# A change to a kernel

A Trainium2 kernel in Tile for eight cores. Each change is traced through the code before it is run; then its result is given, and at the end why.

## The inputs

From the reference program:

~~~python
D_MODEL = 1024
BATCH = 1
SEQ = 1024
DEPTH = 1
D_MIX = D_MODEL
RWKV_WIDTH = D_MIX // 2
RWKV_HEAD = 64
RWKV_HEADS = RWKV_WIDTH // RWKV_HEAD
GMLP_WIDTH = D_MIX - RWKV_WIDTH
GMLP_GROUPS = 8
GMLP_GROUP_DIM = GMLP_WIDTH // GMLP_GROUPS
CHUNK = 128
DECAY_LORA = 64
AAA_LORA = 64
GATE_LORA = 128
D_FF = 2816
RMS_EPS = 1e-6
GN_EPS = 64e-5
LN_EPS = 1e-5
FFN_RES_SCALE = 0.5
D_SHIFT = 3 * RWKV_WIDTH + DECAY_LORA + AAA_LORA + GATE_LORA
D_IN = D_SHIFT + 2 * GMLP_WIDTH
kernel_name = "hymba_rwkv7_gmlp_macaron"
_first_inputs = setup_float32
_narrow_inputs = setup_float32
~~~

The reference program's inputs, by name, type and shape, before any split over the cores:

~~~text
x: bfloat16 [1, 1024, 1024]
ffn1_norm: bfloat16 [1, 1024]
ffn1_w1: bfloat16 [1, 1024, 2816]
ffn1_w3: bfloat16 [1, 1024, 2816]
ffn1_w2: bfloat16 [1, 2816, 1024]
mix_norm: bfloat16 [1, 1024]
w_in: bfloat16 [1, 1024, 2816]
mu_shift: bfloat16 [1, 1792]
w0: bfloat16 [1, 512]
w_lora_up: bfloat16 [1, 64, 512]
a0: bfloat16 [1, 512]
a_lora_up: bfloat16 [1, 64, 512]
g_lora_up: bfloat16 [1, 128, 512]
k_k: bfloat16 [1, 512]
k_a: bfloat16 [1, 512]
r_k: bfloat16 [1, 8, 64]
gn_w: bfloat16 [1, 512]
gn_b: bfloat16 [1, 512]
sgu_ln_g: bfloat16 [1, 512]
sgu_ln_b: bfloat16 [1, 512]
sgu_w: bfloat16 [1, 8, 128, 128]
sgu_b: bfloat16 [1, 8, 128]
w_out: bfloat16 [1, 1024, 1024]
ffn2_norm: bfloat16 [1, 1024]
ffn2_w1: bfloat16 [1, 1024, 2816]
ffn2_w3: bfloat16 [1, 1024, 2816]
ffn2_w2: bfloat16 [1, 2816, 1024]
final_norm: bfloat16 [1024]
~~~

## The kernel

This version passes the check below. Parts that the changes do not touch are left out, as marked.

~~~python
from concourse import mybir
import concourse.bass as bass
import concourse.tile as tile
from concourse.replica_groups import get_cc_xor_peer_info
BF = mybir.dt.bfloat16
F32 = mybir.dt.float32
U16 = mybir.dt.uint16
ACT = mybir.ActivationFunctionType
ALU = mybir.AluOpType
AX = mybir.AxisListType.X
M8 = ("core_a", "core_b", "hbm")
GROUPS = [list(range(8))]
# ... lines 13 to 33 left out
def bc(ap, n):
    return ap.unsqueeze(1).broadcast_to([ap.shape[0], n, ap.shape[1]])
def bl(ap, n):
    return ap.unsqueeze(2).broadcast_to([ap.shape[0], ap.shape[1], n])
def kernel(tc, ins, outs):
    nc = tc.nc
    V, S, G, T, D = nc.vector, nc.scalar, nc.gpsimd, nc.tensor, nc.sync
    pid = D.partition_id()
    from contextlib import ExitStack
    with ExitStack() as es:
# ... lines 44 to 47 left out
        def bank(dt=F32):
            return pp.tile([128, 512 if dt == F32 else 1024], dt, name="bank", tag="bank")
        SYNC = mybir.DependencyInfo(mybir.DependencyClass.Sync, mybir.DependencyReason.DATA)
        xin = ins["x"][0]
        n1c = cp.tile([128, 8], BF, name="n1c")
        with nc.allow_non_contiguous_dma(reason="small"):
            D.dma_start(out=n1c[:], in_=ins["ffn1_norm"][0].rearrange("(k p) -> p k", p=128))
# ... lines 55 to 58 left out
        def load_ffn(n, after=None):
            class Q:
                def dma_start(self, **k):
                    i = nc.sync.dma_start(**k)
                    if after is not None:
                        tc.add_manual_dep(i.ins, after, SYNC, reason="after the exchanges")
# ... lines 65 to 68 left out
            s1 = ins[f"ffn{n}_w1"][0].rearrange("(k p) f -> p k f", p=128)
            s3 = ins[f"ffn{n}_w3"][0].rearrange("(k p) f -> p k f", p=128)
            cut = (0, 1, 2, 4, 6, 8) if n == 1 else (0, 8)
            for k0, k1 in zip(cut, cut[1:]):
                D.dma_start(out=w1[:, k0:k1, :], in_=s1[:, k0:k1, :])
                D.dma_start(out=w3[:, k0:k1, :], in_=s3[:, k0:k1, :])
# ... lines 75 to 77 left out
            D.dma_start(out=w2[:, 0:2, :], in_=ins[f"ffn{n}_w2"][0][0:256, :].rearrange("(k p) f -> p k f", p=128))
            D.dma_start(out=w2[0:96, 2, :], in_=ins[f"ffn{n}_w2"][0][256:352, :])
# ... lines 80 to 89 left out
        wsrc = ins["w_in"][0].rearrange("(k p) f -> p k f", p=128)
        mixg = cp.tile([128, 1024], BF, name="mixg")
        D.dma_start(out=mixg[:], in_=ins["mix_norm"][0:1, :].broadcast_to([128, 1024]))
        for a in range(0, 8, 2):
            D.dma_start(out=win[:, a:a + 2, :], in_=wsrc[:, a:a + 2, 0:1792])
        wba = wp.tile([128, 8, 672], BF, name="wba")
        hv = cp.tile([128, 10, 64], BF, name="hv")
        W0, A0, KK, KA, RK, GW, GB, MU = 0, 1, 2, 3, 4, 5, 6, 7
        for i, nm in enumerate(("w0", "a0", "k_k", "k_a", "r_k", "gn_w", "gn_b")):
            s = ins[nm][0] if nm == "r_k" else ins[nm]
            D.dma_start(out=hv[:, i, :], in_=s[0:1, :].broadcast_to([128, 64]))
        mus = ins["mu_shift"][0:1, 0:1536].rearrange("o (i h j) -> o i h j", i=3, h=8)
# ... lines 102 to 104 left out
        with nc.allow_non_contiguous_dma(reason="small"):
            D.dma_start(out=mul[:], in_=ins["mu_shift"][0, 1536:1792].rearrange("(k p) -> p k", p=128))
        wup = cp.tile([128, 128], BF, name="wup")
        G.memset(wup[:], 0.0)
        D.dma_start(out=wup[0:64, 0:64], in_=ins["w_lora_up"][0])
        D.dma_start(out=wup[64:128, 64:128], in_=ins["a_lora_up"][0])
        gup = cp.tile([128, 64], BF, name="gup")
        D.dma_start(out=gup[:], in_=ins["g_lora_up"][0])
        D.dma_start(out=wba[:], in_=wsrc[:, :, 1792:2464])
# ... lines 114 to 116 left out
        def late_loads(after):
            for i in (D.dma_start(out=wout[:], in_=ins["w_out"][0].rearrange("(k p) f -> p k f", p=128)),
                      D.dma_start(out=n2g[:], in_=ins["ffn2_norm"][0:1, :].broadcast_to([128, 1024])),
                      D.dma_start(out=fng[:], in_=ins["final_norm"][:].unsqueeze(0).broadcast_to([128, 1024]))):
                tc.add_manual_dep(i.ins, after, SYNC, reason="after the exchanges")
        lng = cp.tile([128, 512], BF, name="lng")
        D.dma_start(out=lng[:], in_=ins["sgu_ln_g"][0:1, :].broadcast_to([128, 512]))
        lnb = cp.tile([128, 512], BF, name="lnb")
        D.dma_start(out=lnb[:], in_=ins["sgu_ln_b"][0:1, :].broadcast_to([128, 512]))
        wsg = ap.tile([128, 8, 128], BF, name="wsg")
        D.dma_start(out=wsg[:], in_=ins["sgu_w"][0].rearrange("g t s -> t g s"))
        sgb8 = cp.tile([8, 128], BF, name="sgb8")
        D.dma_start(out=sgb8[:], in_=ins["sgu_b"][0])
        guph = cp.tile([128, 64], BF, name="guph")
        def sel(t, pat, cm, base, op, fill, src=None):
            G.affine_select(out=t, in_=src if src is not None else t, pattern=pat, compare_op=op, fill=fill, base=base, channel_multiplier=cm)
# ... lines 133 to 135 left out
        epsc = cp.tile([128, 4], F32, name="epsc")
        for i, e in enumerate((1e-6, 1e-5, 64e-5, 0.0)):
            V.memset(epsc[:, i:i + 1], e)
# ... lines 139 to 146 left out
        class Act:
            def _note(self, i):
                if acts["set"] is not None:
                    tc.add_manual_dep(i.ins, acts["set"], NOSYNC, reason="order")
                acts["prev"].append(i.ins.name)
                return i
            def activation(self, *a, **k):
                return self._note(nc.scalar.activation(*a, **k))
            def copy(self, *a, **k):
                return self._note(nc.scalar.copy(*a, **k))
            def mul(self, *a, **k):
                return self._note(nc.scalar.mul(*a, **k))
        S = Act()
        def act_set(name):
            p = nc.scalar.preload_act_table_set(name)
            for q in acts["prev"]:
                tc.add_manual_dep(p.ins, q, NOSYNC, reason="order")
            if not acts["prev"] and acts["set"] is not None:
                tc.add_manual_dep(p.ins, acts["set"], NOSYNC, reason="order")
            acts["prev"], acts["set"] = [], p.ins.name
        LNEXP, SILU, GELU = "natural_log_exp_and_others", "silu_and_others", "gelu_and_others"
        hT = [[ap.tile([128, 512], BF, name=f"hT{f}_{h}", tag=f"hT{f}_{h}") for h in range(2)] for f in range(3)]
        def up_wide(fw, rhs, th, mid=None):
            us = [(bank(), bank()) for _ in FT]
            for k in range(8):
                if mid is not None:
# ... lines 173 to 177 left out
        def up_one(fw, rhs, th, f):
            fo, fn = FT[f]
            u1, u3 = bank(), bank()
# ... lines 181 to 186 left out
        mark = {}
        def ffn_down_rs(w2):
# ... lines 189 to 194 left out
            with tc.collective(replica_groups=GROUPS, shared_outs=recv, sems=3) as cc:
                for q, (co, cw) in enumerate(PIECES):
                    for tt in range(8):
                        ps = bank()
# ... lines 199 to 203 left out
                        else:
                            mark["cast"] = V.tensor_scalar(part[q][:, tt, :], ps[:, 0:cw], 0.5, None, ALU.mult).ins.name
                    inc = cc.remote_dma_broadcast_einops(recv[q], part[q], remote_sem=cc.sems[q], rearrange="R p S f -> S p R f")
                    cc.wait_inc(cc.sems[q], inc, acquire=[recv[q]])
        def rms_scale(ss, n):
            rs = ap.tile([128, n], F32, name="rs", tag=f"rs{n}", bufs=2)
            S.activation(rs[:], ss, ACT.Ln, bias=epsc[:, 0:1])
            S.activation(rs[:], rs[:], ACT.Exp, scale=-0.5)
# ... lines 212 to 215 left out
        def stage1(h, kss):
            for ks in kss:
                bs = {k2: bank(BF) for k2 in ks}
                for i in range(4):
                    for k2 in ks:
                        for kk in range(2):
                            T.transpose(bs[k2][:, kk * 512 + i * 128: kk * 512 + (i + 1) * 128], xr[h * 4 + i][:, (k2 * 2 + kk) * 128:(k2 * 2 + kk + 1) * 128], idn[:])
                for k2 in ks:
                    for kk in range(2):
                        V.tensor_scalar(xT[h][:, k2 * 2 + kk, :], bs[k2][:, kk * 512:(kk + 1) * 512], n1f[:, k2 * 2 + kk:k2 * 2 + kk + 1], None, ALU.mult)
        def stage1_sq(h):
            ss = ap.tile([128, 4], F32, name="ss", tag="ss", bufs=2)
            for i in range(4):
                jk = ap.tile([128, 1024], BF, name="junk", tag="junk", bufs=2)
                S.activation(jk[:], xr[h * 4 + i], ACT.Square, scale=1.0 / 32, accum_out=ss[:, i:i + 1])
            return rms_scale(ss[:], 4)
        def stage1b(h, rs):
# ... lines 233 to 235 left out
            b = bank()
# ... lines 237 to 245 left out
        r1 = lambda k, th: xT[th][:, k, :]
        with tc.manual_schedule(engines={ET.PE, ET.Activation, ET.DVE}):
            act_set(LNEXP)
            wz = bank()
# ... lines 250 to 262 left out
            us = up_wide(f1, r1, 0, mid)
            stage1b(1, s1_)
            pend = list(us)
            for f in range(3):
                gated1(*pend.pop(0))
                pend.append(up_one(f1, r1, 1, f))
            for u in pend:
                gated1(*u)
        wbb = wp.tile([128, 8, 352], BF, name="wbb", tag="w1")
        D.dma_start(out=wbb[:], in_=wsrc[:, :, 2464:2816])
        ffn_down_rs(f1[2])
        act_set(LNEXP)
        def reduce_recv(q, res):
            b = bank()
# ... lines 277 to 281 left out
        def normed(src, pieces, gain, out, keep=None):
            ss = ap.tile([128, len(pieces)], F32, name="ss2", tag=f"ss2{len(pieces)}", bufs=2)
            xg = ap.tile([128, 1024], F32, name="xg", tag="xg")
            for q, (co, cw) in enumerate(pieces):
                jk = ap.tile([128, 1024], BF, name="junk", tag="junk", bufs=2)
                S.activation(jk[:, 0:cw], src[q], ACT.Square, scale=1.0 / 32, accum_out=ss[:, q:q + 1])
                V.tensor_tensor(xg[:, co:co + cw], src[q], gain[:, co:co + cw], ALU.mult)
            s1 = ap.tile([128, 1], F32, name="s1", tag="s1", bufs=2)
            V.tensor_reduce(s1[:], ss[:], AX, ALU.add)
            rs = rms_scale(s1[:], 1)
            if keep is not None:
# ... lines 293 to 295 left out
            S.activation(out[1], xg[:, 512:1024], ACT.Copy, scale=rs[:, 0:1])
            if keep is not None:
                for q, (co, cw) in enumerate(pieces[:-1]):
                    V.tensor_copy(keep[:, co:co + cw], src[q])
        def warm(n):
            b = bank()
            for i in range(n):
                T.matmul(b[:], lhsT=zero[:, 0:128], rhs=zero[:], start=i == 0, stop=i == n - 1)
        x1 = ap.tile([128, 1024], F32, name="x1", tag="x1")
        h2 = ap.tile([128, 1024], BF, name="h2", tag="h2")
        h2T = ap.tile([128, 8, 128], BF, name="h2T")
        def rms_late(get, pieces, gain, h, hT_, keep):
# ... lines 308 to 312 left out
            def gained(q):
# ... lines 314 to 316 left out
                S.activation(jk[:, 0:cw], src[q], ACT.Square, scale=1.0 / 32, accum_out=ss[:, q:q + 1])
            def turned(q):
                co, cw = pieces[q]
                b = bank(BF)
                for k in range(co // 128, (co + cw) // 128):
                    T.transpose(b[:, k * 128 - co:(k + 1) * 128 - co], h[:, k * 128:(k + 1) * 128], idn[:])
                o, i = hT_[:, co // 128:(co + cw) // 128, :], b[:, 0:cw].rearrange("p (k t) -> p k t", t=128)
                V.tensor_copy(o, i) if q == last else S.copy(o, i)
            src = [None] * n
            for q in range(n):
                src[q] = get(q)
                gained(q)
                if q:
                    turned(q - 1)
            turned(last)
            s1 = ap.tile([128, 1], F32, name="s1", tag="s1", bufs=2)
            V.tensor_reduce(s1[:], ss[:], AX, ALU.add)
            rs = rms_scale(s1[:], 1)
            rp = ap.tile([128, 2], BF, name="rp", tag="rp", bufs=2)
            V.tensor_copy(rp[:, 0:1], rs[:])
            V.tensor_tensor(rp[:, 1:2], rs[:], rp[:, 0:1], ALU.subtract)
            def kept():
                for q, (co, cw) in enumerate(pieces):
# ... lines 340 to 354 stand in the diff
        G.memset(onesr[:], 1.0)
        def tri(name, conds, val=1.0):
            t = cp.tile([128, 128], BF, name=name)
            G.memset(t[:], val)
            for cs, ct, b0 in conds:
                sel(t[:], [[ct, 128]], cs, b0, ALU.is_ge, 0.0)
            return t
        c_in = tri("c_in", [(-1, 1, 0)])
        c_ex = tri("c_ex", [(-1, 1, -1)])
        c_gt = tri("c_gt", [(1, -1, -1)])
        half = tri("half", [(-1, 0, 63)])
        l_in = cp.tile([128, 128], BF, name="l_in")
        G.tensor_tensor(l_in[:], c_in[:], half[:], ALU.subtract)
        l_ex = cp.tile([128, 128], BF, name="l_ex")
        G.tensor_tensor(l_ex[:], c_ex[:], half[:], ALU.subtract)
        hones = cp.tile([128, 2], BF, name="hones")
        G.tensor_copy(hones[:, 0:1], half[:, 0:1])
        G.tensor_tensor(hones[:, 1:2], onesr[:, 0:1], half[:, 0:1], ALU.subtract)
        dsh = cp.tile([128, 128], BF, name="dsh")
        G.memset(dsh[:], 0.0)
        sel(dsh[:], [[-1, 128]], 1, 1, ALU.not_equal, 1.0)
        sel(dsh[:], [[-1, 128]], 1, 0, ALU.not_equal, -1.0)
# ... lines 377 to 382 left out
        G.tensor_copy(mk2[:, 1, :], c_in[:])
# ... lines 384 to 393 left out
            m = cp.tile([128, n, b], BF, name=f"levT{b}")
            G.memset(m[:], 1.0)
            sel(m[:], [[-2 * b, n], [0, b]], 1, 0, ALU.is_ge, 0.0)
            sel(m[:], [[2 * b, n], [0, b]], -1, b - 1, ALU.is_ge, 0.0)
            levT[b] = m
        G.tensor_scalar(guph[:], gup[:], 0.5, None, ALU.mult)
        G.tensor_scalar(hv[:, KK, :], hv[:, KK, :], -1.0, None, ALU.mult)
        G.tensor_scalar(hv[:, KA, :], hv[:, KA, :], 0.5, None, ALU.mult)
        aup = cp.tile([128, 2, 64], BF, name="aup")
        dmu = cp.tile([128, 2, 128], BF, name="dmu")
        dmi = cp.tile([128, 2, 128], BF, name="dmi")
        muf = cp.tile([128, 2], F32, name="muf")
        G.tensor_copy(muf[:], mul[:])
        muc = cp.tile([128, 2], F32, name="muc")
        G.tensor_scalar(muc[:], muf[:], -1.0, 1.0, ALU.mult, ALU.add)
        for j in range(2):
            G.tensor_scalar(dmu[:, j, :], idn[:], muf[:, j:j + 1], None, ALU.mult)
            G.tensor_scalar(dmi[:, j, :], idn[:], muc[:, j:j + 1], None, ALU.mult)
        for i, mm_ in enumerate((muc, muf)):
            G.tensor_scalar(aup[64:128, i, :], wup[64:128, 64:128], mm_[64:128, 0:1], None, ALU.mult)
        wsT = cp.tile([128, 8, 128], BF, name="wsT")
        def spatial():
# ... lines 416 to 422 stand in the diff
        def to_T(src, nk, name):
            dst = ap.tile([128, nk, 128], BF, name=name)
            h = nk // 2
            for e in range(2):
                b = bank(BF)
                for k in range(h):
                    T.transpose(b[:, k * 128:(k + 1) * 128], src[:, (e * h + k) * 128:(e * h + k + 1) * 128], idn[:])
                o, i = dst[:, e * h:(e + 1) * h, :], b[:, 0:h * 128].rearrange("p (k t) -> p k t", k=h)
                S.copy(o, i) if e else V.tensor_copy(o, i)
            return dst
        def proj(c0, b=None, k0=0, k1=8, gm=False):
            b = b if b is not None else bank()
            for k in range(k0, k1):
                T.matmul(b[:], lhsT=h2T[:, k, :], rhs=(wba if gm else win)[:, k, c0:c0 + 512], start=k == 0, stop=k == 7)
            return b
        lor = ap.tile([128, 2, 128], BF, name="lor")
        prkv = ap.tile([128, 3, 8, 64], BF, name="prkv")
        rl = [ap.tile([128, 1025], BF, name=f"rl{j}") for j in range(2)]
        for j in range(2):
            G.memset(rl[j][:, 0:1], 0.0)
        rlv = [x[:, 1:1025].rearrange("p (r t) -> p r t", r=8) for x in rl]
        rr = ap.tile([128, 3, 8, 64], BF, name="rr")
        zall = [ap.tile([128, 8, 512], BF, name=f"zall{i}", tag=f"part{i}") for i in range(2)]
        for z in (zall[0][:], zall[1][:, 0:4, :]):
            tc.add_manual_dep(G.memset(z.bitcast(F32), 0.0).ins, mark["cast"], SYNC, reason="after the sends")
        for i in range(4):
            G.tensor_copy(zall[1][:, 4 + i, :].rearrange("p (c t) -> p c t", c=4), bc(idn[:], 4))
# ... lines 450 to 452 left out
        yall = ap.tile([128, 8, 64], BF, name="yall")
# ... lines 454 to 458 left out
        def v4(apx):
            return apx.rearrange("p (c j) -> p c j", c=4)
        def hvb(i):
            return bc(hv[:, i, :], 8)
# ... lines 463 to 468 left out
        R = [St(), St()]
        for g in range(2):
            R[g].g, R[g].c0 = g, 4 * g
        r0, r1 = R
        A = St()
# ... lines 474 to 476 left out
        def proj_ev(i, b, eng):
            if eng:
                S.activation(f3(prkv[:, i]), b[:], ACT.Copy, scale=rs2[:, 0:1])
            else:
                V.tensor_scalar(f3(prkv[:, i]), b[:], rs2[:, 0:1], None, ALU.mult)
        def gate_mm(g):
            R[g].gb = bank()
            T.matmul(R[g].gb[:], lhsT=dmi[:, 1, :], rhs=rl[1][:, 1 + g * 512:1 + (g + 1) * 512], start=True, stop=False)
            T.matmul(R[g].gb[:], lhsT=dmu[:, 1, :], rhs=rl[1][:, g * 512:(g + 1) * 512], start=False, stop=True)
        def gate_th(g):
            R[g].sg = t([128, 512], BF, "sg")
            S.activation(R[g].sg[:], R[g].gb[:], ACT.Tanh, scale=0.5)
        def gate_up():
            A.Lg = bank()
# ... lines 491 to 493 left out
        def gate_out():
            A.gt = t8(BF, "gt")
            S.copy(f3(A.gt[:]), A.Lg[:])
            A.gw = t8(BF, "gw")
            G.tensor_tensor(A.gw[:], A.gt[:], hvb(GW), ALU.mult)
        def decay_lora(g):
            b = bank()
# ... lines 501 to 504 left out
        def rate():
            b = bank()
            T.matmul(b[:], lhsT=onesr[64:65, :], rhs=hv[64:65, A0:A0 + 1, :].broadcast_to([1, 8, 64]), start=True, stop=False)
            for c in range(8):
                for i, o in enumerate((1, 0)):
                    T.matmul(b[:, c * 64:(c + 1) * 64], lhsT=rl[0][64:128, c * 128 + o:c * 128 + o + 128], rhs=aup[64:128, i, :], start=False, stop=c == 7 and i == 1)
            A.tha = ap.tile([128, 8, 64], F32, name="tha", tag="junk", bufs=2)
            S.activation(f3(A.tha[:]), b[:], ACT.Tanh, scale=0.5)
        def decay():
            b = bank()
# ... lines 515 to 518 left out
            S.activation(f3(A.thw[:]), b[:], ACT.Tanh, scale=0.5)
        def sig_w():
            A.sig = ap.tile([128, 8, 64], BF, name="sig", tag="hT2_0")
            V.tensor_scalar(A.sig[:], A.thw[:], 0.5, 0.5, ALU.mult, ALU.add)
        def neg_a():
            A.na = ap.tile([128, 8, 64], BF, name="na", tag="hT2_1")
            V.tensor_scalar(A.na[:], A.tha[:], -0.5, -0.5, ALU.mult, ALU.add)
        A.x = {}
        def shift_pm(i):
            V.tensor_tensor(A.pm[:, i], rr[:, i], hvb(MU + i), ALU.mult)
        def shift(i, eng=1):
            b = bank()
# ... lines 531 to 533 left out
            S.copy(f3(A.rkv[:, i]), b[:]) if eng else V.tensor_copy(f3(A.rkv[:, i]), b[:])
            A.x[i] = A.rkv[:, i]
        def t(shape, dt, name, bufs=2):
            return rw.tile(shape, dt, name=name, tag=name, bufs=bufs)
        def t8(dt, name):
            return t([128, 8, 64], dt, name, 1)
        def key_dir():
            V.tensor_tensor(A.nkk[:], A.x[1], hvb(KK), ALU.mult)
            S.activation(A.sq[:], A.nkk[:], ACT.Square)
        def key_sum():
            V.tensor_reduce(A.ss[:], A.sq[:], AX, ALU.add)
            V.tensor_scalar(A.ss[:], A.ss[:], 1e-24, None, ALU.max)
        def key_rs():
            S.activation(A.ss[:], A.ss[:], ACT.Ln, scale=float(2 ** 20))
            S.activation(A.ss[:], A.ss[:], ACT.Exp, scale=-0.5, bias=lnc[:, 0:1])
        def cums():
            sigf = f3(A.sig[:])
            A.Lr, A.La = bank(), bank()
            T.matmul(A.Lr[:], lhsT=l_in[:], rhs=sigf, start=True, stop=True)
            T.matmul(A.La[:], lhsT=l_ex[:], rhs=sigf, start=True, stop=True)
        def exps():
            ep = ap.tile([128, 4, 8, 64], BF, name="ep", tag="xg")
            A.eR, A.eI, A.eA, A.nkn = (ep[:, i] for i in range(4))
            S.activation(f3(A.eR), A.Lr[:], ACT.Exp, scale=KAPPA)
            S.activation(f3(A.eI), A.Lr[:], ACT.Exp, scale=-KAPPA)
            S.activation(f3(A.eA), A.La[:], ACT.Exp, scale=KAPPA)
        def cums2():
            A.Lc, A.em = bank(), bank()
            T.matmul(A.Lc[:], lhsT=c_gt[:], rhs=f3(A.sig[:]), start=True, stop=True)
            for c in range(8):
                T.matmul(A.em[0:64, c * 2:c * 2 + 2], lhsT=A.sig[:, c, :], rhs=hones[:], start=True, stop=True)
        def exps2():
            A.eC = t8(BF, "eC")
            S.activation(f3(A.eC[:]), A.Lc[:], ACT.Exp, scale=KAPPA)
            S.activation(f3(emd[:]), A.em[0:64, 0:16], ACT.Exp, scale=KAPPA)
        def k2_t1():
            A.t1 = ap.tile([128, 8, 64], F32, name="t1", tag="gv")
            kb = ap.tile([128, 2, 8, 64], BF, name="kb", tag="h2")
            A.k2, A.b_ = kb[:, 0], kb[:, 1]
            V.scalar_tensor_tensor(A.t1[:], A.tha[:], -1.0, hvb(KA), ALU.add, ALU.mult)
        def k2_mul():
            V.scalar_tensor_tensor(A.k2, A.t1[:], 1.0, A.x[1], ALU.add, ALU.mult)
        def a_dir():
            V.tensor_tensor(A.nkn, A.nkk[:], bl(A.ss[:], 64), ALU.mult)
            V.tensor_tensor(A.b_, A.nkn, A.na[:], ALU.mult)
        def tilde():
            A.rt, A.kt, A.bt = t8(BF, "rt"), t8(BF, "kt"), t8(BF, "bt")
            A.rhs = t([128, 2, 8, 64], BF, "rhs", 1)
# ... lines 582 to 588 stand in the diff
            b1, b2 = bank(BF), bank(BF)
            for x, b, o in ((A.bt[:], b2, 0), (A.rhs[:, 0], b1, 0), (A.rt[:], b1, 1), (A.kt[:], b2, 1)):
                for q in range(2):
                    T.transpose(b[:, (q * 2 + o) * 128:(q * 2 + o + 1) * 128], x[:, d.c0 + 2 * q:d.c0 + 2 * q + 2, :], idn[:])
            A.mark = S.copy(d.AR[:].rearrange("p q i t -> p (q i t)"), b1[:, 0:512]).ins.name
            V.tensor_copy(d.BK[:].rearrange("p q i t -> p (q i t)"), b2[:, 0:512])
        def pair_M(d):
            d.MN1 = t([128, 4, 2, 128], BF, "MN1")
            d.MN2 = t([128, 4, 2, 128], BF, "MN2")
            d.Tm, d.TT = tslot[2 * d.g], tslot[2 * d.g + 1]
            MN1e = d.MN1[:].rearrange("p (q e) i t -> p q e i t", e=2)
            for e in range(2):
                m = bank()
                pr = slice(e * 64, e * 64 + 64)
                for q in range(2):
                    T.matmul(m[:, q * 128:(q + 1) * 128], lhsT=d.BK[pr, q, 0, :], rhs=d.AR[pr, q, 0, :], start=True, stop=True)
                m2 = bank()
                for q in range(2):
                    T.matmul(m2[:, q * 128:(q + 1) * 128], lhsT=d.AR[pr, q, 0, :], rhs=d.BK[pr, q, 0, :], start=True, stop=True)
                S.copy(MN1e[:, :, e, 0, :], m[:, 0:256].rearrange("p (c t) -> p c t", c=2))
                V.copy_predicated(left(d.Tm.rearrange("p (q e) t -> p q e t", e=2)[:, :, e, :], 1, 0), lev[1][:].unsqueeze(1).broadcast_to([128, 2, 64, 1]).bitcast(U16),
                                  left(m2[:, 0:256].rearrange("p (c t) -> p c t", c=2), 1, 0))
        def pair_M2(d):
            V.copy_predicated(left(d.TT, 1, 1), m4(levT[1], 1).bitcast(U16), left(d.MN1[:, :, 0, :], 1, 1))
        def pair_N(d, which, i, o, msk):
            out = []
            for e in range(2):
                h = {}
                def mm(e=e, h=h):
                    h["m"] = bank()
# ... lines 619 to 621 left out
                def ev(e=e, h=h):
                    de = getattr(d, which)[:].rearrange("p (q e) i t -> p q e i t", e=2)
                    V.tensor_tensor(de[:, :, e, o, :], h["m"][:, 0:256].rearrange("p (c t) -> p c t", c=2), bc(msk[:], 2), ALU.mult)
                out.append((mm, ev))
            return out
        def u2_in(d):
            b = bank()
            for c in range(4):
                T.matmul(b[:, c * 64:(c + 1) * 64], lhsT=d.MN2[:, c, 0, :], rhs=A.x[2][:, d.c0 + c, :], start=True, stop=True)
            S.copy(A.rhs[:, 1, d.c0:d.c0 + 4], v4(b[:, 0:256]))
        def pool_a():
            A.bp, A.kp = t8(BF, "bp"), t8(BF, "kp")
            G.tensor_tensor(A.kp[:], A.k2, A.eC[:], ALU.mult)
            G.tensor_tensor(A.bp[:], A.b_, A.eC[:], ALU.mult)
            A.rk = t8(F32, "rk")
            G.tensor_tensor(A.rk[:], A.x[0], A.k2, ALU.mult)
            G.tensor_tensor(A.rk[:], A.rk[:], hvb(RK), ALU.mult)
            A.dD = t([64, 8, 64], F32, "dD", 1)
            G.tensor_tensor(A.dD[:], bc(idn[0:64, 0:64], 8), bl(emd[:, :, 1], 64), ALU.mult)
        def bonus():
            bs_ = t([128, 8], F32, "bns", 1)
            V.tensor_reduce(bs_[:], A.rk[:], AX, ALU.add)
            gb = t8(F32, "gb")
            G.tensor_tensor(gb[:], A.x[2], bl(bs_[:], 64), ALU.mult)
            G.tensor_tensor(gb[:], gb[:], hvb(GB), ALU.add)
            A.gbf = gb
        def bonus_gate():
            A.gb = t8(BF, "gbb")
            G.tensor_tensor(A.gb[:], A.gbf[:], A.gt[:], ALU.mult)
        LV = (2, 4, 8, 16, 32, 64)
        def level(li, pe=(), dve=(), act=()):
            b = LV[li]
            dve = list(dve)
            yt, yb, zp = {}, {}, {}
            for d in R:
                zp[d.g] = bank()
                for c in range(4):
                    T.matmul(zp[d.g][:, c * 64:(c + 1) * 64], lhsT=d.MN1[:, c, 0, :], rhs=left(d.Tm, b, 0)[:, c], start=True, stop=True)
            for f in pe:
                f()
            for d in R:
                if b < 64:
                    yt[d.g] = bank()
                    T.matmul(yt[d.g][:, 0:256], lhsT=idn[:], rhs=left(d.Tm, b, 0), start=True, stop=False)
                yb[d.g] = bank()
                if d.g == 1 and b < 64:
                    T.matmul(yb[1][:, 0:256], lhsT=idn[:], rhs=left(d.TT, b, 1), start=True, stop=False)
                V.tensor_tensor(left(zslot[li * 2 + d.g], b, 0), zp[d.g][:, 0:256].rearrange("p (c n b) -> p c n b", c=4, b=b), m4(lev[b], b), ALU.mult)
            if b < 64:
                for d in R:
                    zs = zslot[li * 2 + d.g]
                    for c in range(4):
                        T.matmul(yt[d.g][:, c * 64:(c + 1) * 64], lhsT=d.TT[:, c, :], rhs=left(zs, b, 0)[:, c], start=False, stop=c == 3)
                    S.copy(left(d.Tm, b, 0), yt[d.g][:, 0:256].rearrange("p (c n b) -> p c n b", c=4, b=b))
            if dve:
                dve.pop(0)()
            for d in R:
                zs = zslot[li * 2 + d.g]
                on_dve = d.g == 0 or b == 64
                for c in range(4):
                    T.matmul(yb[d.g][:, c * 64:(c + 1) * 64], lhsT=zs[:, c, :], rhs=left(d.TT, b, 1)[:, c], start=on_dve and c == 0, stop=c == 3)
                o, i = left(d.TT, b, 1), yb[d.g][:, 0:256].rearrange("p (c n b) -> p c n b", c=4, b=b)
                if on_dve:
                    V.tensor_tensor(o, i, o, ALU.add)
                else:
                    S.copy(o, i)
            for f in act:
                f()
            for f in dve:
                f()
        def wu(d):
            d.WU = t([128, 4, 2, 64], BF, "WU")
            for h in range(2):
                b = bank()
                for c in range(2 * h, 2 * h + 2):
                    T.matmul(b[:, (c % 2) * 128:(c % 2 + 1) * 128], lhsT=d.TT[:, c, :], rhs=A.rhs[:, :, d.c0 + c, :], start=True, stop=True)
                o, i = d.WU[:, 2 * h:2 * h + 2].rearrange("p c i j -> p (c i j)"), b[:, 0:256]
                S.copy(o, i) if h else V.tensor_copy(o, i)
        def states_in(d):
            WU = d.WU
            nq = 4 - d.g
            d.PT = t([64, 4, 64], BF, "PT")
            d.Q = t([64, 4, 64], F32, "Q")
            b1 = bank()
            for c in range(4):
                T.matmul(b1[0:64, 256 + c * 64:256 + (c + 1) * 64], lhsT=A.bp[:, d.c0 + c, :], rhs=WU[:, c, 1, :], start=True, stop=False)
                T.matmul(b1[0:64, 256 + c * 64:256 + (c + 1) * 64], lhsT=A.kp[:, d.c0 + c, :], rhs=A.x[2][:, d.c0 + c, :], start=False, stop=True)
            for c in range(4):
                T.matmul(b1[0:64, c * 64:(c + 1) * 64], lhsT=WU[:, c, 0, :], rhs=A.bp[:, d.c0 + c, :], start=True, stop=True)
            V.tensor_tensor(d.Q[:, 0:nq], v4(b1[0:64, 256:512])[:, 0:nq], bl(emd[:, d.c0 + 1:d.c0 + 1 + nq, 0], 64), ALU.mult)
            V.tensor_tensor(d.PT[:], v4(b1[0:64, 0:256]), A.dD[:, d.c0:d.c0 + 4], ALU.add)
        def out_g(d):
            d.GT = t([64, 4, 128], BF, "GT")
            b2 = bank()
            for c in range(4):
                T.matmul(b2[0:64, c * 128:(c + 1) * 128], lhsT=d.WU[:, c, 0, :], rhs=d.MN1[:, c, 1, :], start=True, stop=False)
                T.matmul(b2[0:64, c * 128:(c + 1) * 128], lhsT=A.rt[:, d.c0 + c, :], rhs=idn[:], start=False, stop=True)
# ... lines 719 to 727 stand in the diff
            d, c = R[(n - 1) // 4], (n - 1) % 4
            X[n] = t([64, 64], BF, "X", 4)
            if n == 1:
                V.tensor_copy(X[n][:], d.Q[:, c, :])
            else:
                xb = bank()
                T.matmul(xb[0:64, 0:64], lhsT=d.PT[:, c, :], rhs=X[n - 1][:], start=True, stop=True)
# ... lines 735 to 760 stand in the diff
        A.rkv = ap.tile([128, 3, 8, 64], BF, name="rkv")
        A.nkk = ap.tile([128, 8, 64], BF, name="nkk")
        A.sq = ap.tile([128, 8, 64], F32, name="sq")
        A.ss = ap.tile([128, 8], F32, name="kss")
        with tc.collective(replica_groups=GROUPS, shared_outs=[rlv[0], rlv[1], rr[:, 0], rr[:, 1], rr[:, 2]], sems=5) as cc, \
                tc.manual_schedule(engines={ET.PE, ET.Activation, ET.DVE}):
            def lora(j):
                b = bank()
                for k in range(8):
                    T.matmul(b[:, 0:128], lhsT=win[:, k, 1536 + j * 128:1536 + (j + 1) * 128], rhs=h2T[:, k, :], start=k == 0, stop=k == 7)
                return b
            def lora_ev(j, b):
                V.tensor_tensor(lor[:, j, :], b[:, 0:128], rsx[:], ALU.mult)
                ex_bcast(cc, j, rlv[j], lor[:, j, :], repeat="R p f -> S p R f")
            a2a = dict(rearrange="R p S f -> S p R f")
            act_set(GELU)
            lb = lora(0)
            bk = proj(512, None, 0, 4)
            rb = bank()
            for i in range(2):
                T.matmul(rb[:, 0:128], lhsT=rp2[:, i:i + 1].broadcast_to([128, 128]), rhs=idn[:], start=i == 0, stop=i == 1)
            rsx = ap.tile([128, 128], F32, name="rsx")
            V.tensor_copy(rsx[:], rb[:, 0:128])
            lora_ev(0, lb)
            kept1()
            proj_ev(1, proj(512, bk, 4, 8), 1)
            ex_bcast(cc, 2, rr[:, 1], prkv[:, 1], **a2a)
# ... lines 788 to 830 stand in the diff
            act_set(GELU)
# ... lines 832 to 852 stand in the diff
            gate_th(0)
            level(3, [N2A[3][0], N1R[0][0]], [N2A[3][1], N1R[0][1]], [])
            gate_mm(1)
            gate_th(1)
            ln_sq()
            u2_in(r0)
            u2_in(r1)
            level(4, [N1R[1][0], N1R[2][0]], [N1R[1][1], N1R[2][1]], [])
            gate_up()
            gate_out()
# ... lines 863 to 869 stand in the diff
            V.tensor_scalar(gv[:], gv[:], lst[:, 1:2], lst[:, 3:4], ALU.add, ALU.mult)
            G.tensor_tensor(gv[:], gv[:], lng[:], ALU.mult)
            vn = ap.tile([128, 512], BF, name="vn")
            G.tensor_tensor(vn[:], gv[:], lnb[:], ALU.add)
            states_in(r0)
            step(1)
            out_g(r0)
            bonus()
            bonus_gate()
            step(2)
            states_in(r1)
            x2b = [bank(), bank()]
            fill = []
            for q, xx in enumerate((x1h, x1l)):
                for dh in range(2):
                    fill.append((x2b[dh][:], idn[:], xx[:, dh * 512:(dh + 1) * 512], q == 0))
            def filler(n):
# ... lines 887 to 938 stand in the diff
            cc.wait_inc(cc.sems[0], inc, acquire=[yr[:]])
        with tc.manual_schedule(engines={ET.PE, ET.Activation, ET.DVE}):
            warm(4)
            yrT = to_T(yr[:].rearrange("p h j -> p (h j)"), 4, "yrT")
            for dh in range(2):
                for k in range(4):
                    T.matmul(x2b[dh][:], lhsT=yrT[:, k, :], rhs=wout[:, k, dh * 512:(dh + 1) * 512], start=False, stop=k == 3)
            x2 = ap.tile([128, 1024], F32, name="x2", tag="x1")
            h3 = ap.tile([128, 1024], BF, name="h3", tag="h2")
            H2 = ((0, 512), (512, 512))
            normed([x2b[0][:], x2b[1][:]], H2, n2g, [h3[:, 0:512], h3[:, 512:1024]], x2)
            warm(5)
            h3T = to_T(h3, 8, "h3T")
            warm(5)
        x2h, x2l = two_terms(x2, "x2")
        act_set(SILU)
        hat = [ap.tile([128, 2, 8, 256], BF, name=f"ha{i}", tag=f"actT{i}") for i in range(2)]
        ha = [hat[i // 2][:, i % 2] for i in range(4)]
        with tc.collective(replica_groups=GROUPS, shared_outs=ha, sems=4) as cc:
            for i in range(4):
                inc = cc.remote_dma_broadcast_einops(ha[i], h3T[:, i * 2:(i + 1) * 2, :].rearrange("p k t -> p (k t)"), remote_sem=cc.sems[i], repeat="R p f -> S p R f")
                cc.wait_inc(cc.sems[i], inc, acquire=[ha[i]])
# ... lines 961 to 964 left out
        f2 = load_ffn(2, A.mark)
# ... lines 966 to 997 left out
~~~

## The check

Each version is built for the chip and then run in the instruction-level simulator with its race detector on. The run must end, and the outputs must be finite and agree with the reference within bounds. A version can fail by a data race, a semaphore race, a deadlock, NaN or inf, wrong values, a read of memory that it has not written, or a refusal by the build. The simulator fills memory that was never written with NaN and refuses most reads of bytes that still belong to an earlier tile. Tile gives a tile its slot at its first write; tiles of one tag take their slots in the order in which the code first writes them, while other ready work may be reordered; a deadlock over slots is found when the kernel is built. The race detector takes semaphore waits and drains, with what follows from them, as order. Queue order serves between TensorE's matmuls and transposes, except in the row-tile case below; on another engine it does not order a compute instruction's write after an earlier compute instruction's read, whatever the distance. It also counts as data races, when nothing orders them, two engines on one PSUM bank and 32-partition quadrant, reads included; two matmuls from different row tiles of one tiling mode into one bank and quadrant; and two Pool instructions in which different Q7 cores both read or both write the same 16 partitions, the cores being counted from each operand's start partition. A wait on an engine's compute instruction covers its earlier compute instructions. Most reads of SBUF or PSUM bytes last written under another tensor's name are refused, padding included.

## Change 1, to the kernel above

~~~diff
--- before.py
+++ after.py
@@ -340,15 +340,16 @@
                     V.tensor_copy(keep[:, co:co + cw], src[q])
             return rs, rp, kept
         with tc.manual_schedule(engines={ET.PE, ET.Activation, ET.DVE}):
-            warm(8)
             def x1b(q):
                 co, cw = PIECES[q]
                 return reduce_recv(q, [xo[:, co:co + cw]])[:, 0:cw]
             rs2, rp2, kept1 = rms_late(x1b, PIECES, mixg, h2, h2T, x1)
-        def two_terms(x, name):
+        def two_terms(x, name, after=None):
             hi = ap.tile([128, 1024], BF, name=f"{name}h", tag="xh")
             lo_ = ap.tile([128, 1024], BF, name=f"{name}l", tag="xl")
-            G.tensor_copy(hi[:], x[:])
+            i = G.tensor_copy(hi[:], x[:])
+            if after is not None:
+                tc.add_manual_dep(i.ins, after, SYNC, reason="after the exchanges")
             G.tensor_tensor(lo_[:], x[:], hi[:], ALU.subtract)
             return hi, lo_
         onesr = cp.tile([128, 128], BF, name="onesr")
@@ -416,7 +417,8 @@
             wsb = bank(BF)
             for g in range(8):
                 T.transpose(wsb[:, g * 128:(g + 1) * 128], wsg[:, g, :], idn[:])
-            V.tensor_tensor(wsT[:], wsb[:].rearrange("p (g t) -> p g t", g=8), bc(c_in[:], 8), ALU.mult)
+            S.copy(wsT[:].rearrange("p g t -> p (g t)"), wsb[:])
+            G.tensor_tensor(wsT[:], wsT[:], bc(c_in[:], 8), ALU.mult)
         g8 = cp.tile([8, 8, 64], BF, name="g8")
         G.memset(g8[:], 1.0)
         sel(g8[:], [[-1, 8], [0, 64]], 1, 0, ALU.is_equal, 0.0)
@@ -582,7 +584,7 @@
             V.tensor_tensor(A.bt[:], A.b_, A.eI, ALU.mult)
             V.tensor_tensor(A.rhs[:, 0], A.nkn, A.eA, ALU.mult)
             V.tensor_tensor(A.rt[:], A.x[0], A.eR, ALU.mult)
-            V.tensor_tensor(A.kt[:], A.k2, A.eI, ALU.mult)
+            G.tensor_tensor(A.kt[:], A.k2, A.eI, ALU.mult)
         def pair_T(d):
             d.AR = t([128, 2, 2, 128], BF, "AR")
             d.BK = t([128, 2, 2, 128], BF, "BK")
@@ -719,9 +721,10 @@
             S.copy(d.GT[:], b2[0:64, :].rearrange("p (c t) -> p c t", c=4))
         def out_in(d):
             d.yb = bank()
+            d.y3 = bank() if d.g else d.yb
             for c in range(4):
-                o = d.yb[:, c * 64:(c + 1) * 64]
-                T.matmul(o, lhsT=d.MN1[:, c, 1, :], rhs=d.WU[:, c, 1, :], start=c == 0, stop=False)
+                o = (d.yb if c < 3 else d.y3)[:, c * 64:(c + 1) * 64]
+                T.matmul(o, lhsT=d.MN1[:, c, 1, :], rhs=d.WU[:, c, 1, :], start=c == 0 or (d.g == 1 and c == 3), stop=False)
                 T.matmul(o, lhsT=d.MN2[:, c, 1, :], rhs=A.x[2][:, d.c0 + c, :], start=False, stop=False)
         X = {}
         def step(n):
@@ -735,26 +738,29 @@
                 V.scalar_tensor_tensor(X[n][:], xb[0:64, 0:64], emd[:, n, 0:1], d.Q[:, c, :], ALU.mult, ALU.add)
         def out_mm(n):
             d, c = R[n // 4], n % 4
-            T.matmul(d.yb[:, c * 64:(c + 1) * 64], lhsT=d.GT[:, c, :], rhs=X[n][:], start=False, stop=c == 3)
+            T.matmul((d.yb if c < 3 else d.y3)[:, c * 64:(c + 1) * 64], lhsT=d.GT[:, c, :], rhs=X[n][:], start=False, stop=c == 3 or (d.g == 1 and c == 2))
         def gn_stats(d, q0, q1):
             if q0 == 0:
                 d.gst, d.gmv = t([128, 4, 6], F32, "gst"), t([128, 4, 2], F32, "gmv")
+                d.grs, d.yc = t([128, 4], F32, "grs"), t([128, 4, 64], F32, "yc")
             for q in range(q0, q1):
-                V.bn_stats(d.gst[:, q, :], d.yb[:, q * 64:(q + 1) * 64])
-        def gn_rs(d):
-            for q in range(4):
+                V.bn_stats(d.gst[:, q, :], (d.yb if q < 3 else d.y3)[:, q * 64:(q + 1) * 64])
+            for q in range(q0, q1):
                 V.bn_aggr(d.gmv[:, q, :], d.gst[:, q, :])
-            d.grs = t([128, 4], F32, "grs")
-            S.activation(d.grs[:], d.gmv[:, :, 1], ACT.Ln, bias=epsc[:, 2:3])
-            S.activation(d.grs[:], d.grs[:], ACT.Exp, scale=-0.5)
-        def gn_sub(d):
-            d.yc = t([128, 4, 64], F32, "yc")
-            V.tensor_tensor(d.yc[:], v4(d.yb[:, 0:256]), bl(d.gmv[:, :, 0], 64), ALU.subtract)
-        def gn_mid(d, E):
-            E.tensor_tensor(d.yc[:], d.yc[:], A.gw[:, d.c0:d.c0 + 4], ALU.mult)
-        def gn_out(d, E):
-            E.tensor_tensor(d.yc[:], d.yc[:], bl(d.grs[:], 64), ALU.mult)
-            E.tensor_tensor(yall[:, d.c0:d.c0 + 4, :], d.yc[:], A.gb[:, d.c0:d.c0 + 4], ALU.add)
+            S.activation(d.grs[:, q0:q1], d.gmv[:, q0:q1, 1], ACT.Ln, bias=epsc[:, 2:3])
+            S.activation(d.grs[:, q0:q1], d.grs[:, q0:q1], ACT.Exp, scale=-0.5)
+        def gn_rest(d, q0, q1, E):
+            a, b = d.c0 + q0, d.c0 + q1
+            yc = d.yc[:, q0:q1]
+            V.tensor_tensor(yc, v4(d.yb[:, 0:256])[:, q0:q1], bl(d.gmv[:, q0:q1, 0], 64), ALU.subtract)
+            E.tensor_tensor(yc, yc, A.gw[:, a:b], ALU.mult)
+            E.tensor_tensor(yc, yc, bl(d.grs[:, q0:q1], 64), ALU.mult)
+            E.tensor_tensor(yall[:, a:b, :], yc, A.gb[:, a:b], ALU.add)
+        def gn_last(d):
+            yc = d.yc[:, 3, :]
+            V.tensor_scalar(yc, d.y3[:, 192:256], d.gmv[:, 3, 0:1], d.grs[:, 3:4], ALU.subtract, ALU.mult)
+            V.tensor_tensor(yc, yc, A.gw[:, 7], ALU.mult)
+            V.tensor_tensor(yall[:, 7, :], yc, A.gb[:, 7], ALU.add)
         gu = ap.tile([128, 512], BF, name="gu")
         lst = ap.tile([128, 4], F32, name="lst")
         A.pm = ap.tile([128, 3, 8, 64], BF, name="pm")
@@ -788,43 +794,52 @@
             br = proj(0)
             decay_lora(0)
             decay_lora(1)
-            b = proj(1024, None, 0, 4)
+            rate()
+            spatial()
             shift_pm(1)
             proj_ev(0, br, 0)
             ex_bcast(cc, 3, rr[:, 0], prkv[:, 0], **a2a)
             shift(1, 0)
             decay()
-            rate()
+            neg_a()
+            b = proj(1024)
+            key_dir()
             act_set(LNEXP)
-            proj(1024, b, 4, 8)
             lora_b = lora(1)
             winbox.__exit__(None, None, None)
             rw = es.enter_context(tc.sbuf_pool(name="rw", bufs=2, reuse_waits="tile"))
-            key_dir()
             sig_w()
             cums()
+            k2_t1()
             key_sum()
             exps()
             key_rs()
-            neg_a()
-            k2_t1()
             shift_pm(0)
             shift(0)
             proj_ev(2, b, 1)
             ex_bcast(cc, 4, rr[:, 2], prkv[:, 2], **a2a)
             lora_ev(1, lora_b)
-            x1h, x1l = two_terms(x1, "x1")
             k2_mul()
             a_dir()
+            bu = proj(0, gm=True)
+            gv = ap.tile([128, 512], F32, name="gvv", tag="gvv")
+            bv = {}
+            def pv(k0, k1):
+                if k0 == 0:
+                    bv["b"] = bank()
+                for k in range(k0, k1):
+                    T.matmul(bv["b"][:, 0:160], lhsT=h2T[:, k, :], rhs=wba[:, k, 512:672], start=k == 0, stop=False)
+                    T.matmul(bv["b"][:, 160:512], lhsT=h2T[:, k, :], rhs=wbb[:, k, :], start=False, stop=k == 7)
+            pv(0, 8)
             tilde()
-            bu = proj(0, gm=True)
             pair_T(r0)
             late_loads(A.mark)
+            x1h, x1l = two_terms(x1, "x1", A.mark)
             pair_T(r1)
+            pair_M(r0)
+            pair_M(r1)
             cums2()
             exps2()
-            pair_M(r0)
-            pair_M(r1)
             pair_M2(r0)
             pair_M2(r1)
             pool_a()
@@ -832,21 +847,13 @@
             N2A = pair_N(r0, "MN2", 1, 0, c_ex) + pair_N(r1, "MN2", 1, 0, c_ex)
             N1R = pair_N(r0, "MN1", 0, 1, c_in) + pair_N(r1, "MN1", 0, 1, c_in)
             N2R = pair_N(r0, "MN2", 1, 1, c_in) + pair_N(r1, "MN2", 1, 1, c_in)
-            gv = ap.tile([128, 512], F32, name="gv", tag="gv")
-            bv = {}
-            def pv(k0, k1):
-                if k0 == 0:
-                    bv["b"] = bank()
-                for k in range(k0, k1):
-                    T.matmul(bv["b"][:, 0:160], lhsT=h2T[:, k, :], rhs=wba[:, k, 512:672], start=k == 0, stop=False)
-                    T.matmul(bv["b"][:, 160:512], lhsT=h2T[:, k, :], rhs=wbb[:, k, :], start=False, stop=k == 7)
             def ln_sq():
                 V.tensor_scalar(lst[:, 1:2], lst[:, 0:1], -1.0 / 512, None, ALU.mult)
                 ljk = ap.tile([128, 512], BF, name="ljk", tag="s2", bufs=2)
                 S.activation(ljk[:], gv[:], ACT.Square, bias=lst[:, 1:2], accum_out=lst[:, 2:3])
-            level(0, [lambda: pv(0, 4)], [], [lambda: S.activation(gu[:], bu[:], ACT.Gelu, scale=rs2[:, 0:1])])
+            level(0, [], [], [lambda: S.activation(gu[:], bu[:], ACT.Gelu, scale=rs2[:, 0:1])])
             shift_pm(2)
-            level(1, [lambda: pv(4, 8), N2A[0][0]], [N2A[0][1]], [lambda: S.activation(gv[:], bv["b"][:], ACT.Gelu, scale=rs2[:, 0:1], accum_out=lst[:, 0:1])])
+            level(1, [N2A[0][0]], [N2A[0][1]], [lambda: S.activation(gv[:], bv["b"][:], ACT.Gelu, scale=rs2[:, 0:1], accum_out=lst[:, 0:1])])
             shift(2)
             level(2, [N2A[1][0], N2A[2][0]], [N2A[1][1], N2A[2][1]], [])
             gate_mm(0)
@@ -863,7 +870,6 @@
             act_set(LNEXP)
             S.activation(lst[:, 3:4], lst[:, 2:3], ACT.Ln, scale=1.0 / 512, bias=epsc[:, 1:2])
             S.activation(lst[:, 3:4], lst[:, 3:4], ACT.Exp, scale=-0.5)
-            spatial()
             level(5, [N1R[3][0], N2R[0][0]], [N1R[3][1], N2R[0][1]], [])
             wu(r0)
             wu(r1)
@@ -887,52 +893,45 @@
                 for _ in range(n):
                     o, l, r, st = fill.pop(0)
                     T.matmul(o, lhsT=l, rhs=r, start=st, stop=False)
-            filler(1)
             step(3)
             out_g(r1)
             N2R[1][0]()
             N2R[1][1]()
-            filler(1)
+            step(4)
             out_in(r0)
             out_mm(1)
-            step(4)
             b = bank()
             T.matmul(b[:], lhsT=sgb8[:], rhs=g8[:].rearrange("p g d -> p (g d)"), start=True, stop=False)
+            step(5)
+            out_mm(2)
+            out_mm(3)
             for g in range(8):
                 T.matmul(b[:, g * 64:(g + 1) * 64], lhsT=wsT[:, g, :], rhs=vn[:, g * 64:(g + 1) * 64], start=False, stop=g == 7)
-            out_mm(2)
-            out_mm(3)
-            step(5)
+            N2R[2][0]()
+            N2R[2][1]()
+            step(6)
+            N2R[3][0]()
+            N2R[3][1]()
+            out_in(r1)
+            gn_stats(r0, 0, 4)
+            step(7)
+            out_mm(4)
+            out_mm(5)
+            out_mm(6)
+            out_mm(7)
             yg = ap.tile([128, 512], BF, name="yg")
+            gn_rest(r0, 0, 4, G)
+            gn_stats(r1, 0, 3)
+            gn_stats(r1, 3, 4)
+            gn_rest(r1, 0, 3, V)
+            gn_last(r1)
             V.tensor_tensor(yg[:], b[:], gu[:], ALU.mult)
-            filler(1)
-            N2R[2][0]()
-            N2R[3][0]()
-            step(6)
-            N2R[2][1]()
-            N2R[3][1]()
+            filler(4)
             ygT = to_T(yg, 4, "ygT")
             for dh in range(2):
                 for k in range(4):
                     fill.append((x2b[dh][:], ygT[:, k, :], wout[:, 4 + k, dh * 512:(dh + 1) * 512], False))
-            filler(1)
-            step(7)
-            out_in(r1)
-            out_mm(4)
-            out_mm(5)
-            out_mm(6)
-            out_mm(7)
-            gn_stats(r0, 0, 4)
-            gn_rs(r0)
-            gn_sub(r0)
-            gn_mid(r0, G)
-            gn_out(r0, G)
             filler(8)
-            gn_stats(r1, 0, 4)
-            gn_rs(r1)
-            gn_sub(r1)
-            gn_mid(r1, V)
-            gn_out(r1, V)
         yr = ap.tile([128, 8, 64], BF, name="yr")
         with tc.collective(replica_groups=GROUPS, shared_outs=[yr[:]], sems=1) as cc:
             inc = cc.remote_dma_broadcast_einops(yr[:], yall[:], remote_sem=cc.sems[0], rearrange="R p S f -> S p R f")
~~~

### Trace

**1. Hunks in order.**
- `warm(8)` goes: one PSUM bank fewer, no reader.
- `two_terms` gains `after`, a Sync edge on the Pool copy.
- `spatial`: the masked PSUM read on VectorE becomes `S.copy` into `wsT`, then an in-place Pool multiply.
- `A.kt` moves to Pool.
- `out_in`, `out_mm`: chunk 7 gets its own bank `d.y3`.
- `gn_*` functions regrouped into `gn_stats`, `gn_rest`, `gn_last`.
- Exchange body: `rate`, `spatial`, `neg_a`, `key_dir`, `k2_t1`, `proj(1024)`, `pv`, `pair_M` move earlier; `two_terms` moves after `pair_T(r0)`; `gv` takes tag `gvv`.
- Levels 0 and 1 lose `pv`; late `spatial` goes.
- Tail: steps, fillers and norms reordered.

**2. `warm(8)`.** Its bank was only written, and `start=i == 0` opened its own group. No wait or later matmul takes anything from it. The clock may be colder; values are unaffected.

**3. `spatial`.** Eight transposes fill columns 0..127, 384..511 (g=3) and 896..1023 of a BF bank: all 1024 elements. `S.copy(wsT[:].rearrange("p g t -> p (g t)"), wsb[:])` reads all of them on ScalarE, which may read PSUM. Does Pool touch PSUM? `G.tensor_tensor(wsT[:], wsT[:], bc(c_in[:], 8), ALU.mult)` names only SBUF tiles, legal under the Trainium skill's PSUM page, which bars GpSimd from PSUM. All operands start at partition 0 with 128 partitions, so each Q7 core keeps its own rows. The read of `wsT` by the sgu matmuls comes later in code and is tracked through the tile.

**4. `A.kt` on Pool.** Inputs are `A.k2` (slice of `kb`, written by `k2_mul`) and `A.eI` (slice of `ep`, written by `exps`). Both writes precede `tilde()`. The reader is the transpose in `pair_T`, a tracked cross-engine edge. Could Pool sit behind `two_terms`, which waits for `A.mark`? `A.mark` is the copy of `b1`, fed by `A.rhs` and `A.rt`; kt goes to `b2`, and its transposes are last in the loop. Even with the Pool order swapped, the copy of `b1` needs no kt. No cycle.

**5. `two_terms(x1, "x1", A.mark)`.** `A.mark` is set inside `pair_T(r0)`, two lines before use, so the name exists. `x1` was written by `kept1()`. The first TensorE reader of `x1h` is `filler(4)` far below. The later call for `x2` uses the default `None`. Closed by the call order.

**6. Early moves.** `rate()` needs `rl[0]`, as `decay_lora` just before does, plus `hv` and `aup`. It writes `A.tha` in tag `junk` with two buffers. A third junk tile before `k2_t1` would be the danger; the printed lines show none, and `decay`'s `thw` has its allocation in lines left out. Even as a second junk tile it fits. `neg_a` reads `A.tha` after `rate`. `key_dir` reads `A.x[1]`, set by `shift(1, 0)` above it. Its Square now runs under the GELU set; `ln_sq` already issues Square there, and the Trainium skill's activation page lists cheap functions as present in every set only by example, so the remaining support is that the build puts in the load an activation needs. `proj(1024)` and `lora(1)` both read `win` before `winbox.__exit__`; `proj(0, gm=True)` reads `wba`, and `pv` reads `wba` and `wbb`, loaded earlier. `k2_t1` allocates `kb`, first written by `k2_mul`, after the `h2` transposes.

**7. Banks in the exchange.** The count of `pp` is in lines left out; PSUM has eight. After `lora_b`: `b`, `lora_b`, then `Lr`, `La`: 4 live; `exps` frees two; `shift(0)` adds one. `bu`, `bv` then stay: 2. `pair_T`: 4. `pair_M` has m and m2 per e: at most 6 even before either e is evacuated. `cums2`: 4. Level 0: bu, bv, two `zp`, two `yt`, two `yb` = 8, with `zp` freed by DVE meanwhile. The old level 0 reached the same 8 with its `pv`. Level 1: `bu` is freed by Gelu, so bv + `N2A[0]` + 6 = 8. Level 2: two N2A + 6 = 8. Level 5 has no `yt`. No allocation waits for a later reader.

**8. `pv` grouping.** k=0: `start=True` on columns 0..159 clears the bank; 160..511 uses `start=False` on clear bits and overwrites. k=1..7 add; k=7 closes. Values are unchanged, and no other writer enters that bank.

**9. `gv` tag.** `gvv` adds 512 × 4 = 2 KiB per partition; the total cannot be formed since pool sizes are left out. `t1` keeps `gv`. First write of `gv` is the Gelu in level 1, before every reader.

**10. Split bank.** For r0, `d.y3` is `d.yb`, with start only at c=0: as before. For r1: c=0 starts yb, c=1 and 2 overwrite on clear bits, c=3 starts y3. `out_mm(4..6)` land in yb, `stop` at c=2; `out_mm(7)` in y3 columns 192:256. Readers: `bn_stats` q=0..2 from yb, q=3 from y3 at 192:256; `gn_rest(r1, 0, 3, V)` slices `[:, 0:3]`, so unwritten yb columns 192:255 stay unread; `gn_last` reads y3. Each matches.

**11. Norm arithmetic.** Old: ((y−mean)·gw)·rs + gb. `gn_rest` keeps it; `gn_last` does (y−mean)·rs, then gw and gb at index 7 = c0+3. The [P,1] scalars `gmv` and `grs` are both F32, as the Trainium skill's scalar-operand page asks of two pointers. `gn_rest` runs its PSUM subtract on V even with `E` = G, so Pool sees only SBUF. `gn_stats(r1, 3, 4)` has q0=3 and reuses tiles made at q0=0. Its local `b` does not replace the outer sgu bank.

**12. X slots and step order.** Tag `X` has 4 slots. X1..X4 fill them by `step(4)`. X5 needs X1 free: readers are step 2 and `out_mm(1)`, both issued before `step(5)`. X6 needs X2: `out_mm(2)` precedes. X7 needs X3: `out_mm(3)` precedes. `out_mm(4)` still finds X4. `states_in(r1)` precedes step 5, whose `d.Q[:, 0]` is r1; step 7 uses c=2 < nq=3. `N2R[1]` precedes `out_in(r0)`; `N2R[2]` and `[3]` precede `out_in(r1)`.

**13. Fillers and tail banks.** The list holds 4 entries: x2b[0] start, x2b[1] start, then two adds. `filler(4)` takes them all; 8 more are appended and `filler(8)` takes those. Earlier four `filler(1)` did the same. Banks: yb r0, sgu `b`, yb r1, y3, one `xb` = 5; then x2b at the filler: at most 7, and `yg` reads `b` before that. No stall.

**14. Queue cross-check.** DVE meets `gn_stats(r0)` before step 7; its matmuls `out_mm(3)` are already earlier on PE. PE meets `to_T(yg)` after `out_mm(7)`, and DVE's route to `yg` needs only those. Engines advance in compatible order.

**15. Weighing.** No fault follows from the printed lines. The riskiest new access is r1's split accumulation, closed by `start=c == 0 or (d.g == 1 and c == 3)` together with `(d.yb if q < 3 else d.y3)`. What remains open is the 2 KiB of `gvv` against a total that cannot be formed. The forecast is that the version passes.

Verdict before the run: it passes the check (chance of passing: 80 in 100).

### Result

The version passed the check.

## Why change 1 passed

A near version read memory that it had not written, or went out of bounds:

~~~text
concourse.bass_interp.WorkerFailure: Worker process crashed during simulation: 1 (exit code 1), 2 (exit code 1), 3 (exit code 1), 4 (exit code 1), 5 (exit code 1), 6 (exit code 1), 7 (exit code 1), 8 (exit code 1)
Worker 1 raised RuntimeError: Attempt to read data for sbuf tensor MN2_1042 (id: 142) accessed memory that's potentially conflicting with
- win_140 (line 86, id: 13)
(The other workers' errors are in this exception's `raised`, and on stderr.)
~~~

From that version to this one:

~~~diff
--- before.py
+++ after.py
@@ -894,5 +894,4 @@
                     o, l, r, st = fill.pop(0)
                     T.matmul(o, lhsT=l, rhs=r, start=st, stop=False)
-            out_in(r0)
             step(3)
             out_g(r1)
@@ -900,4 +899,5 @@
             N2R[1][1]()
             step(4)
+            out_in(r0)
             out_mm(1)
             b = bank()
~~~

The place where it could most easily break is the read of `MN2` in `out_in(r0)`. For c = 0..3 the line `T.matmul(o, lhsT=d.MN2[:, c, 1, :], ...)` reads the second half of every chunk's block.

`pair_N` returns one (matmul, evacuation) pair per e, and with `"p (q e) i t -> p q e i t"` e = 0 covers chunks 0 and 2, e = 1 chunks 1 and 3. `N2R[0]`, run inside `level(5, ...)`, therefore fills r0's chunks 0 and 2, and only `N2R[1]` fills 1 and 3. This version calls `N2R[1][0]()` and `N2R[1][1]()`, then `step(4)`, then `out_in(r0)`, so all four chunks are written first.

The near version called `out_in(r0)` before `step(3)`, ahead of `N2R[1]`; no tracked write of the second half of chunks 1 and 3 existed to wait for. Its message says the read of `MN2_1042` met bytes of `win_140`. `rw` is opened right after `winbox.__exit__`, so the tile likely lies over `win`'s old space; chunk 1 is likely the first bad read.

The deciding rule comes from the check and its message: most reads of bytes that still belong to an earlier tile are refused, this matmul read of `MN2` among them. The code decides that here they are written first. r1 is covered alike: `N2R[2]` and `N2R[3]` run before `out_in(r1)`.

On a chip. No chip run of this version is shown, and a pass in the simulator leaves that open.

The trace in hindsight. The forecast was right. Step 12 decided it with "`N2R[1]` precedes `out_in(r0)`", but did not work out which chunks that call fills, and step 15 ranked the split accumulation riskiest instead.

Step 14 is false in "DVE's route to `yg` needs only those": `gn_rest(r1, 0, 3, V)`, ahead of `yg` on VectorE, also waits for `d.grs` from ScalarE and for `A.gw` and `A.gb` from Pool. None of these waits for `to_T(yg)`, so no cycle follows. Step 1 is wrong that `proj(1024)` moves earlier as a whole: its last four k steps do, but its first four, formerly `proj(1024, None, 0, 4)` right after `decay_lora(1)`, now come later, after `neg_a()`. The local `b` in step 11 is in `gn_rest`; `gn_stats` has none. Neither slip changes the forecast.

Step 7's 6 counts one `pair_M` call. Steps 6, 7 and 9 rested on left-out lines: `thw`, the pool's bank count and the space total. The pass settles, for build and simulator, the doubts over space and bank slots.

To carry over. When a consumer that reads all chunks of a tile is moved among deferred writers kept in a list, work out which chunks of which tile each list entry fills and check that every entry that fills what the consumer reads is called before the consumer.
